# Extra warm-up matmuls on the tensor engine in the start-up section, around the input transposes and before the first projection

A Trainium2 kernel in raw Bass, reviewed for correctness before it was run.

## The reference

~~~python
import jax, jax.numpy as jnp
from jax import lax
import numpy as np
D_MODEL = 1024
BATCH = 1
SEQ = 256
DEPTH = 2
N_CONV_LAYERS = DEPTH // 2
N_ATTN_LAYERS = DEPTH - N_CONV_LAYERS
CONV_WIDTH = 3
HEAD_DIM = 64
N_HEADS = D_MODEL // HEAD_DIM
BRANCHES = ((128, 1), (512, 4), (2048, 16))
N_BRANCHES = len(BRANCHES)
Q_WIDTH = N_BRANCHES * N_HEADS * HEAD_DIM
D_FF = -(-8 * D_MODEL // (3 * 256)) * 256
ROPE_THETA = 10000.0
RMS_EPS = 1e-6
NEG_INF = -1e30
def rms_norm(x, g):
    xf = x.astype(jnp.float32)
    y = xf * lax.rsqrt(jnp.mean(xf * xf, axis=-1, keepdims=True) + RMS_EPS)
    return (y * g.astype(jnp.float32)).astype(x.dtype)
def rope(t, positions):
    half = HEAD_DIM // 2
    inv_freq = ROPE_THETA ** (-jnp.arange(half, dtype=jnp.float32) / half)
    ang = positions.astype(jnp.float32)[..., None] * inv_freq
    cos = jnp.cos(ang)[:, :, None, :]
    sin = jnp.sin(ang)[:, :, None, :]
    t1 = t[..., :half].astype(jnp.float32)
    t2 = t[..., half:].astype(jnp.float32)
    out = jnp.concatenate([t1 * cos - t2 * sin, t2 * cos + t1 * sin], axis=-1)
    return out.astype(t.dtype)
def short_conv_mixer(x, w_in, conv_w, w_out):
    b_gate, c_gate, h = jnp.split(x @ w_in, 3, axis=-1)
    u = c_gate * h
    rhs = conv_w[:, None, :].astype(u.dtype)
    conv = lax.conv_general_dilated(
        u, rhs, window_strides=(1,), padding=[(CONV_WIDTH - 1, 0)],
        dimension_numbers=("NWC", "WIO", "NWC"), feature_group_count=u.shape[-1])
    return (b_gate * conv) @ w_out
def swiglu(x, w_gate_up, w_down):
    g, u = jnp.split(x @ w_gate_up, 2, axis=-1)
    return (jax.nn.silu(g) * u) @ w_down
def dilated_branch(q, k, v, window, dilation):
    band = window // dilation
    B, S, H, Dh = q.shape
    chunk = dilation * band
    Sp = -(-S // chunk) * chunk
    nb = Sp // chunk
    pad = ((0, 0), (0, Sp - S), (0, 0), (0, 0))
    def to_blocks(t):
        t = jnp.pad(t, pad).reshape(B, nb, band, dilation, H, Dh)
        return t.transpose(0, 3, 4, 1, 2, 5)
    def with_prev(t):
        prev = jnp.pad(t, ((0, 0), (0, 0), (0, 0), (1, 0), (0, 0), (0, 0)))[:, :, :, :-1]
        return jnp.concatenate([prev, t], axis=4)
    qb = to_blocks(q * (HEAD_DIM ** -0.5))
    kk = with_prev(to_blocks(k))
    vv = with_prev(to_blocks(v))
    s = jnp.einsum("brhnqd,brhnkd->brhnqk", qb, kk).astype(jnp.float32)
    qi = jnp.arange(band)[:, None]
    kj = jnp.arange(2 * band)[None, :]
    dist = qi + band - kj
    in_band = (dist >= 0) & (dist <= band)
    has_prev = (kj >= band)[None] | (jnp.arange(nb)[:, None, None] > 0)
    mask = in_band[None] & has_prev
    s = jnp.where(mask, s, NEG_INF)
    m = jnp.max(s, axis=-1)
    p = jnp.exp(s - m[..., None])
    l = jnp.sum(p, axis=-1)
    o = jnp.einsum("brhnqk,brhnkd->brhnqd", p, vv.astype(jnp.float32)) / l[..., None]
    lse = m + jnp.log(l)
    o = o.transpose(0, 3, 4, 1, 2, 5).reshape(B, Sp, H, Dh)[:, :S]
    lse = lse.transpose(0, 3, 4, 1, 2).reshape(B, Sp, H)[:, :S]
    return o, lse
def dilated_attention_mixer(x, positions, k_sh, v_sh, w_q, w_o):
    B, S, _ = x.shape
    q = (x @ w_q).reshape(B, S, N_BRANCHES * N_HEADS, HEAD_DIM)
    q = rope(q, positions).reshape(B, S, N_BRANCHES, N_HEADS, HEAD_DIM)
    outs, lses = [], []
    for g, (window, dilation) in enumerate(BRANCHES):
        o, lse = dilated_branch(q[:, :, g], k_sh[:, :, g], v_sh[:, :, g], window, dilation)
        outs.append(o)
        lses.append(lse)
    wts = jax.nn.softmax(jnp.stack(lses, axis=0), axis=0)
    o = jnp.einsum("gbsh,gbshd->bshd", wts, jnp.stack(outs, axis=0))
    return o.astype(x.dtype).reshape(B, S, N_HEADS * HEAD_DIM) @ w_o
def shared_kv(h, positions, kv_norm, w_kv):
    B, S, _ = h.shape
    kv = (rms_norm(h, kv_norm) @ w_kv).reshape(B, S, 2, N_BRANCHES * N_HEADS, HEAD_DIM)
    k = rope(kv[:, :, 0], positions).reshape(B, S, N_BRANCHES, N_HEADS, HEAD_DIM)
    v = kv[:, :, 1].reshape(B, S, N_BRANCHES, N_HEADS, HEAD_DIM)
    return k, v
def first_inputs(seed: int = 0) -> dict:
    key = jax.random.key(seed)
    ks = jax.random.split(key, 20)
    f32 = jnp.float32
    def w(k, shape, fan_in):
        return jax.random.normal(k, shape, f32) * (fan_in ** -0.5)
    def gain(k, shape):
        return 1.0 + 0.05 * jax.random.normal(k, shape, f32)
    x = jax.random.normal(ks[0], (BATCH, SEQ, D_MODEL), f32)
    offset = jax.random.randint(ks[1], (BATCH, 1), 0, 4096, dtype=jnp.int32)
    positions = offset + jnp.arange(SEQ, dtype=jnp.int32)[None, :]
    nA, nB = N_CONV_LAYERS, N_ATTN_LAYERS
    return {
        "x": x,
        "positions": positions,
        "mix_norm_pre": gain(ks[2], (DEPTH, D_MODEL)),
        "mix_norm_post": gain(ks[3], (DEPTH, D_MODEL)),
        "ffn_norm_pre": gain(ks[4], (DEPTH, D_MODEL)),
        "ffn_norm_post": gain(ks[5], (DEPTH, D_MODEL)),
        "ffn_w_gate_up": w(ks[6], (DEPTH, D_MODEL, 2 * D_FF), D_MODEL),
        "ffn_w_down": w(ks[7], (DEPTH, D_FF, D_MODEL), D_FF),
        "conv_w_in": w(ks[8], (nA, D_MODEL, 3 * D_MODEL), D_MODEL),
        "conv_w": w(ks[9], (nA, CONV_WIDTH, D_MODEL), CONV_WIDTH),
        "conv_w_out": w(ks[10], (nA, D_MODEL, D_MODEL), D_MODEL),
        "kv_norm": gain(ks[11], (D_MODEL,)),
        "w_kv": w(ks[12], (D_MODEL, 2 * Q_WIDTH), D_MODEL),
        "w_q": w(ks[13], (nB, D_MODEL, Q_WIDTH), D_MODEL),
        "w_o": w(ks[14], (nB, N_HEADS * HEAD_DIM, D_MODEL), N_HEADS * HEAD_DIM),
    }
def first_block(x, positions, mix_norm_pre, mix_norm_post, ffn_norm_pre, ffn_norm_post,
              ffn_w_gate_up, ffn_w_down, conv_w_in, conv_w, conv_w_out,
              kv_norm, w_kv, w_q, w_o):
    h = x
    for layer in range(DEPTH):
        if layer == N_CONV_LAYERS:
            k_sh, v_sh = shared_kv(h, positions, kv_norm, w_kv)
        hn = rms_norm(h, mix_norm_pre[layer])
        if layer < N_CONV_LAYERS:
            y = short_conv_mixer(hn, conv_w_in[layer], conv_w[layer], conv_w_out[layer])
        else:
            j = layer - N_CONV_LAYERS
            y = dilated_attention_mixer(hn, positions, k_sh, v_sh, w_q[j], w_o[j])
        h = h + rms_norm(y, mix_norm_post[layer])
        f = swiglu(rms_norm(h, ffn_norm_pre[layer]), ffn_w_gate_up[layer], ffn_w_down[layer])
        h = h + rms_norm(f, ffn_norm_post[layer])
    return h
DEPTH_2 = 1
ATTN_HEADS = 8
HEAD_DIM_2 = D_MODEL // 16
ATTN_WIDTH = ATTN_HEADS * HEAD_DIM_2
ROPE_DIM = HEAD_DIM_2 // 4
ROPE_THETA_2 = 500000.0
MOBA_BLOCK = 256
MOBA_TOP_K = 3
QUERY_CHUNK = 64
POOL_WINDOWS = (2, 4, 8, 16)
POOL_GROUPS = len(POOL_WINDOWS)
POOL_WIDTH = D_MODEL // 2
POOL_GROUP_DIM = POOL_WIDTH // POOL_GROUPS
N_BRANCHES_2 = 2
IN_WIDTH = 3 * ATTN_WIDTH + POOL_WIDTH + N_BRANCHES_2 * D_MODEL
D_FF_2 = 2816
EPS = 1e-6
NEG_INF_2 = -1e30
def rmsnorm(x, g):
    xf = x.astype(jnp.float32)
    y = xf * lax.rsqrt(jnp.mean(xf * xf, axis=-1, keepdims=True) + EPS)
    return (y * g.astype(jnp.float32)).astype(x.dtype)
def apply_partial_rotary(x, positions):
    half = ROPE_DIM // 2
    inv_freq = ROPE_THETA_2 ** (-jnp.arange(half, dtype=jnp.float32) / half)
    ang = positions.astype(jnp.float32)[:, None] * inv_freq[None, :]
    cos = jnp.cos(ang).astype(x.dtype)
    sin = jnp.sin(ang).astype(x.dtype)
    x1 = x[..., :half]
    x2 = x[..., half:ROPE_DIM]
    return jnp.concatenate([x1 * cos - x2 * sin, x2 * cos + x1 * sin, x[..., ROPE_DIM:]], axis=-1)
def moba_attention(q, k, v):
    B, H, S, Dh = q.shape
    nb = -(-S // MOBA_BLOCK)
    pad = nb * MOBA_BLOCK - S
    k_p = jnp.pad(k, ((0, 0), (0, 0), (0, pad), (0, 0)))
    v_p = jnp.pad(v, ((0, 0), (0, 0), (0, pad), (0, 0)))
    k_blk = k_p.reshape(B, H, nb, MOBA_BLOCK, Dh)
    v_blk = v_p.reshape(B, H, nb, MOBA_BLOCK, Dh)
    k_mean = jnp.mean(k_blk.astype(jnp.float32), axis=3).astype(k.dtype)
    top_k = min(MOBA_TOP_K, nb)
    scale = Dh ** -0.5
    n_chunks = S // QUERY_CHUNK
    gather_blocks = jax.vmap(jax.vmap(lambda kb, idx: kb[idx]))
    def chunk(c):
        start = c * QUERY_CHUNK
        qc = lax.dynamic_slice_in_dim(q, start, QUERY_CHUNK, axis=2)
        q_pos = start + jnp.arange(QUERY_CHUNK)
        own = start // MOBA_BLOCK
        s_blk = jnp.einsum('bhqd,bhnd->bhqn', qc, k_mean).astype(jnp.float32)
        s_blk = jnp.where(jnp.arange(nb) < own, s_blk, -jnp.inf)
        _, sel = lax.top_k(s_blk, top_k)
        sel_valid = sel < own
        k_sel = gather_blocks(k_blk, sel)
        v_sel = gather_blocks(v_blk, sel)
        logit_sel = jnp.einsum('bhqd,bhqkld->bhqkl', qc, k_sel).astype(jnp.float32) * scale
        logit_sel = jnp.where(sel_valid[..., None], logit_sel, NEG_INF_2)
        k_own = lax.dynamic_index_in_dim(k_blk, own, axis=2, keepdims=False)
        v_own = lax.dynamic_index_in_dim(v_blk, own, axis=2, keepdims=False)
        logit_own = jnp.einsum('bhqd,bhld->bhql', qc, k_own).astype(jnp.float32) * scale
        k_pos_own = own * MOBA_BLOCK + jnp.arange(MOBA_BLOCK)
        logit_own = jnp.where(k_pos_own[None, :] <= q_pos[:, None], logit_own, NEG_INF_2)
        n_sel = top_k * MOBA_BLOCK
        logits = jnp.concatenate(
            [logit_sel.reshape(B, H, QUERY_CHUNK, n_sel), logit_own], axis=-1)
        p = jax.nn.softmax(logits, axis=-1).astype(v.dtype)
        p_sel = p[..., :n_sel].reshape(B, H, QUERY_CHUNK, top_k, MOBA_BLOCK)
        p_own = p[..., n_sel:]
        return (jnp.einsum('bhqkl,bhqkld->bhqd', p_sel, v_sel)
                + jnp.einsum('bhql,bhld->bhqd', p_own, v_own))
    outs = lax.map(chunk, jnp.arange(n_chunks))
    return outs.transpose(1, 2, 0, 3, 4).reshape(B, H, S, Dh)
def multiscale_pool_mixer(u, w_pool, pool_scale):
    B, S, _ = u.shape
    ug = u.reshape(B, S, POOL_GROUPS, POOL_GROUP_DIM).astype(jnp.float32)
    cs = jnp.cumsum(ug, axis=1)
    t = jnp.arange(S, dtype=jnp.float32)[None, :, None]
    groups = []
    for g, w in enumerate(POOL_WINDOWS):
        c = cs[:, :, g]
        c_prev = jnp.pad(c, ((0, 0), (w, 0), (0, 0)))[:, :S]
        count = jnp.minimum(t + 1.0, float(w))
        groups.append((c - c_prev) / count - ug[:, :, g])
    pooled = jnp.stack(groups, axis=2).astype(u.dtype)
    mixed = jnp.einsum('bsgc,gcd->bsgd', pooled, w_pool)
    return mixed.reshape(B, S, POOL_WIDTH) * pool_scale
def causal_depthwise_conv(u, w, b):
    S = u.shape[1]
    kw = w.shape[0]
    up = jnp.pad(u, ((0, 0), (kw - 1, 0), (0, 0)))
    out = up[:, 0:S] * w[0]
    for j in range(1, kw):
        out = out + up[:, j:j + S] * w[j]
    return out + b
def hybrid_layer(x, norm_mix_g, w_in, b_gate, q_norm_g, k_norm_g, w_pool, pool_scale,
                 w_branch_attn, w_branch_pool, w_out, norm_ffn_g, w_up, conv_w, conv_b, w_down):
    B, S, D = x.shape
    h = rmsnorm(x, norm_mix_g)
    proj = h @ w_in
    q, k, v, u_pool, gate_logits = jnp.split(
        proj, [ATTN_WIDTH, 2 * ATTN_WIDTH, 3 * ATTN_WIDTH, 3 * ATTN_WIDTH + POOL_WIDTH], axis=-1)
    def heads(t):
        return t.reshape(B, S, ATTN_HEADS, HEAD_DIM_2).transpose(0, 2, 1, 3)
    pos = jnp.arange(S)
    q = apply_partial_rotary(rmsnorm(heads(q), q_norm_g), pos)
    k = apply_partial_rotary(rmsnorm(heads(k), k_norm_g), pos)
    attn = moba_attention(q, k, heads(v)).transpose(0, 2, 1, 3).reshape(B, S, ATTN_WIDTH)
    pooled = multiscale_pool_mixer(u_pool, w_pool, pool_scale)
    gates = jax.nn.sigmoid(gate_logits + b_gate).reshape(B, S, N_BRANCHES_2, D)
    mixed = gates[:, :, 0] * (attn @ w_branch_attn) + gates[:, :, 1] * (pooled @ w_branch_pool)
    x = x + mixed @ w_out
    h2 = rmsnorm(x, norm_ffn_g)
    up = causal_depthwise_conv(h2 @ w_up, conv_w, conv_b)
    gate, val = jnp.split(up, 2, axis=-1)
    return x + (jax.nn.silu(gate) * val) @ w_down
def second_inputs(seed: int = 0) -> dict:
    key = jax.random.key(seed)
    ks = jax.random.split(key, 17)
    L = DEPTH_2
    f32 = jnp.float32
    def nrm(k, shape, scale):
        return jax.random.normal(k, shape, f32) * scale
    return {
        "x": nrm(ks[0], (BATCH, SEQ, D_MODEL), 1.0),
        "norm_mix_g": 1.0 + nrm(ks[1], (L, D_MODEL), 0.02),
        "w_in": nrm(ks[2], (L, D_MODEL, IN_WIDTH), D_MODEL ** -0.5),
        "b_gate": nrm(ks[3], (L, N_BRANCHES_2 * D_MODEL), 0.1),
        "q_norm_g": 1.0 + nrm(ks[4], (L, HEAD_DIM_2), 0.02),
        "k_norm_g": 1.0 + nrm(ks[5], (L, HEAD_DIM_2), 0.02),
        "w_pool": nrm(ks[6], (L, POOL_GROUPS, POOL_GROUP_DIM, POOL_GROUP_DIM), POOL_GROUP_DIM ** -0.5),
        "pool_scale": 1.0 + nrm(ks[7], (L, POOL_WIDTH), 0.1),
        "w_branch_attn": nrm(ks[8], (L, ATTN_WIDTH, D_MODEL), ATTN_WIDTH ** -0.5),
        "w_branch_pool": nrm(ks[9], (L, POOL_WIDTH, D_MODEL), POOL_WIDTH ** -0.5),
        "w_out": nrm(ks[10], (L, D_MODEL, D_MODEL), D_MODEL ** -0.5),
        "norm_ffn_g": 1.0 + nrm(ks[11], (L, D_MODEL), 0.02),
        "w_up": nrm(ks[12], (L, D_MODEL, 2 * D_FF_2), D_MODEL ** -0.5),
        "conv_w": nrm(ks[13], (L, CONV_WIDTH, 2 * D_FF_2), CONV_WIDTH ** -0.5),
        "conv_b": nrm(ks[14], (L, 2 * D_FF_2), 0.02),
        "w_down": nrm(ks[15], (L, D_FF_2, D_MODEL), D_FF_2 ** -0.5),
    }
def second_block(x, norm_mix_g, w_in, b_gate, q_norm_g, k_norm_g, w_pool, pool_scale,
              w_branch_attn, w_branch_pool, w_out, norm_ffn_g, w_up, conv_w, conv_b, w_down):
    for l in range(DEPTH_2):
        x = hybrid_layer(x, norm_mix_g[l], w_in[l], b_gate[l], q_norm_g[l], k_norm_g[l],
                         w_pool[l], pool_scale[l], w_branch_attn[l], w_branch_pool[l], w_out[l],
                         norm_ffn_g[l], w_up[l], conv_w[l], conv_b[l], w_down[l])
    return x
def setup_inputs(seed=0):
    out = dict(first_inputs(seed))
    for name, value in second_inputs(seed + 1).items():
        if name != "x":
            out[name + "_2"] = value
    return out
def reference(
    x, positions, mix_norm_pre, mix_norm_post, ffn_norm_pre, ffn_norm_post, ffn_w_gate_up,
    ffn_w_down, conv_w_in, conv_w, conv_w_out, kv_norm, w_kv, w_q, w_o, norm_mix_g_2, w_in_2,
    b_gate_2, q_norm_g_2, k_norm_g_2, w_pool_2, pool_scale_2, w_branch_attn_2, w_branch_pool_2,
    w_out_2, norm_ffn_g_2, w_up_2, conv_w_2, conv_b_2, w_down_2,
):
    x = first_block(
        x, positions, mix_norm_pre, mix_norm_post, ffn_norm_pre, ffn_norm_post, ffn_w_gate_up,
        ffn_w_down, conv_w_in, conv_w, conv_w_out, kv_norm, w_kv, w_q, w_o,
    )
    return second_block(
        x, norm_mix_g_2, w_in_2, b_gate_2, q_norm_g_2, k_norm_g_2, w_pool_2, pool_scale_2,
        w_branch_attn_2, w_branch_pool_2, w_out_2, norm_ffn_g_2, w_up_2, conv_w_2, conv_b_2,
        w_down_2,
    )
_drawn_inputs = setup_inputs
def setup_inputs(seed=0):
    import zlib
    import numpy as np
    out = dict(_drawn_inputs(seed))
    spreads = {}
    factors = {'norm_mix_g_2': 8.0,
     'b_gate_2': 6.418,
     'q_norm_g_2': 8.0,
     'k_norm_g_2': 8.0,
     'pool_scale_2': 2.897,
     'norm_ffn_g_2': 7.173,
     'conv_b_2': 7.83}
    for name, (base, spread) in spreads.items():
        noise = np.random.default_rng([zlib.crc32(name.encode()), seed]).standard_normal(out[name].shape)
        drawn = base * np.exp(spread * noise) if base else spread * noise
        out[name] = __import__('jax').numpy.asarray(drawn.astype(out[name].dtype))
    for name, factor in factors.items():
        out[name] = (out[name] * factor).astype(out[name].dtype)
    return out
~~~

## The kernel before

This version passed the check below.

Parts that the change does not touch are left out, as marked.

~~~python
from contextlib import ExitStack
import numpy as np
import concourse.bass as bass
from concourse import mybir
F32 = mybir.dt.float32
F32R = mybir.dt.float32r
BF16 = mybir.dt.bfloat16
I32 = mybir.dt.int32
ALU = mybir.AluOpType
ACT = mybir.ActivationFunctionType
AX = mybir.AxisListType
ds = bass.ds
P = 128
D = 1024
T = 256
KD = D // P
DFF = 2816
KF = DFF // P
HD = 64
QW = 3 * D
AW = 512
EPS = 1e-6
NEG = -1e30
QSCALE = HD ** -0.5
BRANCHES = ((128, 1), (512, 4), (2048, 16))
POOL_WINDOWS = (2, 4, 8, 16)
DOWN_KT = (6, 6, 5, 5)
DOWN_K0 = (0, 6, 12, 17)
PI_SAFE = 3.1415925
TWO_PI_PARTS = (6.28125, 0.0019340515136718750, 1.2556659146e-6)
ROUND = 12582912.0
VECS = [[("mix_norm_pre", 16), ("conv_w", 24)],
# ... lines 33 to 55 left out
def build(nc, a, out):
# ... lines 57 to 59 left out
    with ctx:
        ctx.enter_context(nc.sbuf_tensor("arena", [P, free // 4 - 16], F32))
# ... lines 62 to 71 left out
        def sem(name):
            return ctx.enter_context(nc.semaphore(name))
        SLOT = 3072
# ... lines 75 to 93 left out
        ident = at("ident", [P, P], F32)
        ones = at("ones", [P, P], F32)
        cos = at("cos", [P, T], F32)
        sin = at("sin", [P, T], F32)
# ... lines 98 to 151 left out
        ps = ctx.enter_context(nc.psum_tensor("ps", [P, 8, 512], F32))
# ... lines 153 to 214 left out
        TOTAL = len(chunk_at)
# ... lines 216 to 309 left out
        BY_TOKEN = ((0, 0), (0, 1), (1, 0), (1, 1))
        BY_HALF = ((0, 0), (1, 0), (0, 1), (1, 1))
        Y_ORDER = {1: BY_TOKEN, 2: BY_HALF, 3: BY_TOKEN, 4: BY_HALF, 5: BY_HALF, 6: BY_HALF}
        Y_BANK = {1: ((4, 6), (5, 7)), 2: ((6, 2), (7, 3)), 3: ((0, 2), (1, 3)), 4: ((6, 2), (7, 3)),
                  5: ((3, 0), (7, 4)), 6: ((4, 6), (5, 7))}
        SQUARE_BANK = {1: (2, 1), 2: (0, 1), 3: (4, 6), 4: (0, 1)}
        TURN_BANK = {1: ((2, 3), (4, 6)), 2: ((4, 5), (6, 7)), 3: ((4, 5), (6, 7)), 4: ((4, 5), (6, 7))}
        PAIR_TURN = {5: ((1, 5), (2, 6))}
        ROW_BANK = {0: 6, 2: 7, 4: 7, 5: 7}
        ROW_INDEX = {0: 0, 2: 1, 4: 2, 5: 3}
# ... lines 320 to 397 left out
        N_CONST = 16 * (sum(len(g) for g in VECS[1:]) + 3)
        TILE_BANK_0, V_BANK = (0, 1, 2, 3, 4, 5), (0, 1)
        S_AT = 3 * 512
        O_AT = 7 * 512 + 256
        ROPES, TURNS = 3 * 8, 2
        HEADS, PAIRS = 16, 8
        PAIR_S, PAIR_O = (4, 6), 5
# ... lines 405 to 461 left out
                        sp.dma_start(dst[:], a[src]).then_inc(hybrid_in, 16)
                    for w, src in enumerate(("q_norm_g_2", "k_norm_g_2")):
                        sp.dma_start(g_qk[:, w, :], a[src].broadcast_to([P, HD])).then_inc(hybrid_in, 16)
                if ph.name == "qkv":
                    for j in range(3):
                        load(ph, j, 0)
                    with sp.Fori(1, ph.count // 4) as i:
                        for j in range(3):
                            load(ph, j, i)
                elif ph.loops:
                    run(sp, ph, lambda j, i: load(ph, j, i))
                else:
                    for l in range(2 if ph is phases[0] else 0, ph.count):
                        if ph.name == "conv_out" and l == 2:
                            load_post(1)
                        load(ph, l % 4, l // 4)
            for n, (t, half) in enumerate(Y_ORDER[6]):
                sp.wait_ge(out_set, n + 1)
                sp.dma_start(out[0, t * P:(t + 1) * P, half * 512:(half + 1) * 512], h[:, t, half_cols(half)])\
                    .then_inc(out_stored, 16)
            sp.wait_ge(out_stored, 4 * 16)
        @block.tensor
        def _(pe):
            def ready(ph, j, i, bank=True):
                pe.wait_ge(lo_ready, ph.n2(j, i) + 2)
                n = ph.n0 + j + (4 * i if isinstance(i, int) else 0)
                if bank and (used[n] > 0 or not isinstance(i, int)):
                    pe.wait_ge(emptied[n % 4], used[n] if isinstance(i, int) else i + used[n])
            def feature_major(ph, j, hi, lo, bank=None, kt=None, k0=0, signal=True, tile=None, middle=None):
                s = (ph.n0 + j) % 4
                bank = s if bank is None else bank
                wh, wl = slot(w_hi, s, ph), slot(w_lo, s, ph)
                kt = ph.kt if kt is None else kt
                for m in range(ph.cols // P):
                    if m == 1 and middle:
                        middle()
                    c, o = slice(m * P, (m + 1) * P), ps[:, bank, m * T:(m + 1) * T]
                    for k in range(kt):
                        if tile and m == 0:
                            tile(k)
                        low = lo[k // 4][:, k % 4, :] if isinstance(lo, list) else lo[:, k, :]
                        nc.tensor.matmul(o, wh[:, k0 + k, c], hi[:, k, :], start=(k == 0), stop=False)
                        nc.tensor.matmul(o, wh[:, k0 + k, c], low, start=False, stop=False)
                        ins = nc.tensor.matmul(o, wl[:, k0 + k, c], hi[:, k, :], start=False, stop=(k == kt - 1))
                if signal:
                    ins.then_inc(product_done, 1)
            def feature_major_first(ph, j, hi, lo, bi):
                s = (ph.n0 + j) % 4
                wh, wl = slot(w_hi, s, ph), slot(w_lo, s, ph)
                outs = [(slice(m * P, (m + 1) * P), ps[:, s, m * T:(m + 1) * T]) for m in range(2)]
                for part in range(2):
                    k0, k1 = ph.part(j, part)
                    pe.wait_ge(hi_ready, ph.n2(j, 0) + part + 1)
                    for k in range(k0, k1):
                        pe.wait_ge(norm_hi, norm_count(bi, 0, 0, k))
                        for m, (c, o) in enumerate(outs):
                            nc.tensor.matmul(o, wh[:, k, c], hi[:, k, :], start=(k == 0 and m == 0), stop=False,
                                             skip_group_check=True)
                    for k in range(k0, k1):
                        pe.wait_ge(norm_split, norm_count(bi, 0, 0, k))
                        for c, o in outs:
                            nc.tensor.matmul(o, wh[:, k, c], lo[:, k, :], start=False, stop=False, skip_group_check=True)
                    pe.wait_ge(lo_ready, ph.n2(j, 0) + part + 1)
                    for k in range(k0, k1):
                        for c, o in outs:
                            ins = nc.tensor.matmul(o, wl[:, k, c], hi[:, k, :], start=False, stop=(k == KD - 1),
                                                   skip_group_check=True)
                ins.then_inc(product_done, 1)
            def feature_part(ph, j, hi, lo, bi, k0, k1):
                s = (ph.n0 + j) % 4
                wh, wl = slot(w_hi, s, ph), slot(w_lo, s, ph)
                for k in range(k0, k1):
                    pe.wait_ge(norm_split, norm_count(bi, 0, 0, k))
                    for m in range(2):
                        c, o = slice(m * P, (m + 1) * P), ps[:, s, m * T:(m + 1) * T]
                        flags = dict(stop=(k == KD - 1), skip_group_check=True)
                        nc.tensor.matmul(o, wh[:, k, c], hi[:, k, :], start=(k == 0 and m == 0), **flags)
                        nc.tensor.matmul(o, wh[:, k, c], lo[:, k, :], start=False, **flags)
                        ins = nc.tensor.matmul(o, wl[:, k, c], hi[:, k, :], start=False, **flags)
                return ins
            def tokens(ph, j, t, ks, bank, hi, lo, k0=0, first=False, last=False, tile=None):
                s = (ph.n0 + j) % 4
                wh, wl = slot(w_hi, s, ph, j % 4), slot(w_lo, s, ph, j % 4)
                o = ps[:, bank, 0:ph.cols]
                for k in ks:
                    if tile:
                        tile(k0 + k)
                    low = lo[(k0 + k) // 4][:, (k0 + k) % 4, tok(t)] if isinstance(lo, list) else lo[:, k0 + k, tok(t)]
                    high = hi[:, k0 + k, tok(t)]
                    flags = dict(stop=(last and k == ks[-1]), skip_group_check=True)
                    nc.tensor.matmul(o, high, wh[:, k, :], start=(first and k == ks[0]), **flags)
                    nc.tensor.matmul(o, high, wl[:, k, :], start=False, **flags)
                    ins = nc.tensor.matmul(o, low, wh[:, k, :], start=False, **flags)
                return ins
            def tokens_high(ph, j, t, ks, bank, hi, bi, k0=0):
                s = (ph.n0 + j) % 4
                wh, wl = slot(w_hi, s, ph, j % 4), slot(w_lo, s, ph, j % 4)
                o = ps[:, bank, 0:ph.cols]
                for k in ks:
                    pe.wait_ge(norm_hi, norm_count(bi, t, 0, k0 + k))
                    nc.tensor.matmul(o, hi[:, k0 + k, tok(t)], wh[:, k, :], start=(k0 + k == 0), stop=False,
                                     skip_group_check=True)
                    nc.tensor.matmul(o, hi[:, k0 + k, tok(t)], wl[:, k, :], start=False, stop=False,
                                     skip_group_check=True)
            def tokens_hi_weights(ph, j, t, ks, bank, hi, lo, bi, r, k0=0, between=None):
                wh, o = slot(w_hi, (ph.n0 + j) % 4, ph, j % 4), ps[:, bank, 0:ph.cols]
                pe.wait_ge(hi_ready, ph.n2(j, 0) + 2)
                for k in ks:
                    pe.wait_ge(norm_hi, norm_count(bi, t, r, k0 + k))
                    nc.tensor.matmul(o, hi[:, k0 + k, tok(t)], wh[:, k, :], start=(k0 + k == 0), stop=False,
                                     skip_group_check=True)
                if between:
                    between()
                for k in ks:
                    pe.wait_ge(norm_split, norm_count(bi, t, r, k0 + k))
                    nc.tensor.matmul(o, lo[:, k0 + k, tok(t)], wh[:, k, :], start=False, stop=False,
                                     skip_group_check=True)
            def tokens_lo_weights(ph, j, t, ks, bank, hi, k0=0):
                wl, o = slot(w_lo, (ph.n0 + j) % 4, ph, j % 4), ps[:, bank, 0:ph.cols]
                pe.wait_ge(lo_ready, ph.n2(j, 0) + 2)
                for k in ks:
                    ins = nc.tensor.matmul(o, hi[:, k0 + k, tok(t)], wl[:, k, :], start=False, stop=(k == ks[-1]),
                                           skip_group_check=True)
                return ins
            def tokens_low(ph, j, t, ks, bank, lo, bi, k0=0):
                s = (ph.n0 + j) % 4
                wh = slot(w_hi, s, ph, j % 4)
                o = ps[:, bank, 0:ph.cols]
                for k in ks:
                    pe.wait_ge(norm_split, norm_count(bi, t, 0, k0 + k))
                    ins = nc.tensor.matmul(o, lo[:, k0 + k, tok(t)], wh[:, k, :], start=False, stop=(k0 + k == KD - 1),
                                           skip_group_check=True)
                return ins
            def turn_x(bi, t, half):
                pe.wait_ge(h_set, h_count(bi, t, half))
                bank = TURN_BANK[bi][t][half]
                for k in range(4):
                    c = half * 512 + k * P
                    ins = nc.tensor.transpose(ps[:, bank, k * P:(k + 1) * P], h[:, t, c:c + P], ident[:])
                ins.then_inc(x_turned, 1)
            def turn_x_pairs(bi, half):
                pe.wait_ge(h_set, h_count(bi, 1, half))
                for k in range(4):
                    for t in range(2):
                        c, c0 = half * 512 + k * P, k % 2 * T + t * P
                        ins = nc.tensor.transpose(ps[:, PAIR_TURN[bi][half][k // 2], c0:c0 + P], h[:, t, c:c + P],
                                                  ident[:])
                ins.then_inc(x_turned, 1)
            def row(bi):
                pe.wait_ge(consts_set, 1)
                pe.wait_ge(diag_set, ROW_INDEX[bi] + 1)
                for t in range(2):
                    ins = nc.tensor.matmul(ps[:, ROW_BANK[bi], t * P:(t + 1) * P], ones[:], diag[bi][:, t, :], start=True,
                                           stop=True, skip_group_check=True)
                ins.then_inc(row_done, 1)
            def turn_pair(ph, u, p, guard=True):
                pe.wait_ge(mid_done, 2 * u + (2 * pair0[ph.name] + 2))
                if guard:
                    pe.wait_ge(mid_split, u + (unit0[ph.name] - 1))
                for m in range(2):
                    for t in range(2):
                        c0 = m * T + t * P
                        ins = nc.tensor.transpose(ps[:, 4 + p, c0:c0 + P], mid_t[:, p, t, m * P:(m + 1) * P], ident[:])
                ins.then_inc(act_turned, 1)
            def token_major(ph, j, t, bank, hi, lo, signal=0, tile=None, done=product_done, parity=False):
                s = (ph.n0 + j) % 4
                wh, wl = slot(w_hi, s, ph), slot(w_lo, s, ph)
                o = ps[:, bank, 0:384]
                for k in range(KD):
                    if tile:
                        tile(k)
                    if parity:
                        high, low = by_parity(hi[:, k, :])[:, t, :], by_parity(lo[:, k, :])[:, t, :]
                    else:
                        high, low = hi[:, k, tok(t)], lo[:, k, tok(t)]
                    nc.tensor.matmul(o, high, wh[:, k, :], start=(k == 0), stop=False)
                    nc.tensor.matmul(o, high, wl[:, k, :], start=False, stop=False)
                    ins = nc.tensor.matmul(o, low, wh[:, k, :], start=False, stop=(k == KD - 1))
                if signal:
                    ins.then_inc(done, signal)
            def tile_in(bi, t, r):
                return lambda k: pe.wait_ge(norm_split, norm_count(bi, t, r, k))
            def turn_vectors(g, bank):
                n, c = sum(r for _, r in VECS[g]), sum(r for q in VECS[:g] for _, r in q)
                return nc.tensor.transpose(ps[:, bank, c:c + n], vec_rows[0:n, g, :], ident[0:n, 0:n])
            pe.wait_ge(consts_set, 1)
            for _ in range(8):
                nc.tensor.matmul(ps[:, 7, 0:P], ones[:], ones[:], start=True, stop=True, skip_group_check=True)
            pe.wait_ge(ident_in, 16)
            for k in range(KD):
                if k % 4 == 0:
                    pe.wait_ge(x_in if k == 0 else x_rest_in, 2 * 16)
                for t in range(2):
                    c = (k % 2 * 2 + t) * P
                    ins = nc.tensor.transpose(ps[:, 4 + k // 2, c:c + P], h[:, t, k * P:(k + 1) * P], ident[:])
                if k % 2 == 1:
                    ins.then_inc(turned_in, 1)
                if k == 1:
                    pe.wait_ge(gain_in, len(VECS[0]) * 16)
                    turn_vectors(0, 3).then_inc(turned_in, 1)
            def turn_probs(src, at_, n):
                for kt in range(2):
                    for g in range(n):
                        for qt in range(kt, 2):
                            s0 = g * P if qt == 0 else n * P + g * 256 + kt * P
                            d0 = at_ + (g * 256 + qt * P if kt == 0 else n * 256 + g * P)
                            ins = nc.tensor.transpose(flat[:, d0:d0 + P], src[:, s0:s0 + P], ident[:])
                ins.then_inc(prob_turned, 1)
            def turn_parity():
                pe.wait_ge(col_set, 2 * 2 + 2)
                for t in range(2):
                    for c in range(2):
                        ins = nc.tensor.matmul(ps[t * HD:t * HD + HD, 7, T + c:T + c + 1], by_parity(ident[:])[:, c, :], rcol[:, t:t + 1],
                                               start=True, stop=True, skip_group_check=True)
                ins.then_inc(parity_turned, 1)
            def feature_tile(ph, j, g, bank, both):
                s = (ph.n0 + j) % 4
                wh, wl = slot(w_hi, s, ph), slot(w_lo, s, ph)
                c, o = tok(g), ps[:, bank, :].rearrange("p (w t) -> p w t", w=2)
                for k in range(KD):
                    x = both[:, :, k * T:(k + 1) * T]
                    nc.tensor.matmul(o, wh[:, k, c], x, start=(k == 0), stop=False, skip_group_check=True)
                    ins = nc.tensor.matmul(o[:, 0, :], wl[:, k, c], x[:, 0, :], start=False, stop=(k == KD - 1),
                                           skip_group_check=True)
                return ins
            def attn_step(i, project, attend):
                ph, q = by_name["qkv"], i - 1
                first = isinstance(i, int) and i == 0
                tail = isinstance(i, int) and i == 8
                second = isinstance(i, int) and i == 1
                banks = TILE_BANK_0
                def score():
                    if isinstance(i, int) and i == 1:
                        pe.wait_ge(v_stored, 1)
                    pe.wait_ge(roped, q * 3 + 3)
                    for qt in range(2):
                        for g in range(3):
                            k = slice(0, T) if g == 0 else tok(qt)
                            for hh in range(2):
                                f = slice(hh * HD, (hh + 1) * HD)
                                o0 = S_AT + hh * 1024 + qt * 512 + (0, 256, 384)[g]
                                ins = nc.tensor.matmul(flat[:, o0:o0 + k.stop - k.start], qkT[f, g, tok(qt)], qkT[f, 3 + g, k],
                                                       start=True, stop=True, skip_group_check=True)
                                if (qt, g) == (1, 2):
                                    ins.then_inc(scored, 1)
                def turn_p():
                    pe.wait_ge(max_set, q * 2 + 2)
                    if not (isinstance(i, int) and i == 1):
                        pe.wait_ge(o_stored, q)
                    for hh in range(2):
                        pe.wait_ge(prob_set, q * 2 + (hh + 1))
                        for qt in range(2):
                            for block in range(4):
                                s0, d0 = hh * 1024 + qt * 512 + block * P, S_AT + hh * 1024 + block * T + qt * P
                                ins = nc.tensor.transpose(flat[:, d0:d0 + P], prob[:, s0:s0 + P], ident[:])
                    ins.then_inc(prob_turned, 1)
                def value(q):
                    pe.wait_ge(prob_stored, q + 1)
                    pe.wait_ge(v_stored, q + 1)
                    for g in range(3):
                        for kt in range(2):
                            for hh in range(2):
                                f = slice(hh * HD, (hh + 1) * HD)
                                p0 = hh * 1024 + ((kt * T) if g == 0 else (g + 1) * T + kt * P)
                                o0 = O_AT if g == 0 else O_AT + kt * P
                                w = T if g == 0 else P
                                ins = nc.tensor.matmul(flat[f, o0:o0 + w], v_tok[:, kt, g * P + hh * HD:g * P + (hh + 1) * HD],
                                                       prob[:, p0:p0 + w], start=(g == 0 and kt == 0), stop=(g == 2),
                                                       skip_group_check=True)
                    ins.then_inc(head_done, 1)
                def turn_raw(w):
                    pe.wait_ge(raw_copied, 3 + w)
                    for t in range(2):
                        for g in range(3):
                            c = (w * 3 + g) * T + t * P
                            ins = nc.tensor.transpose(flat[:, c:c + P], qk_raw[:, 2 * w + t, g * P:(g + 1) * P], ident[:])
                    ins.then_inc(qk_turned, 1)
                def project_tile(m):
                    j, g, bank = m // 3, m % 3, m % 3
                    if g == 0:
                        ready(ph, j, i, bank=False)
                    if m >= 3:
                        pe.wait_ge(qk_summed_up, i * 6 + (m - 8))
                    elif second:
                        pe.wait_ge(roped, m + 1)
                    elif m == 2:
                        pe.wait_ge(qk_summed_up, i * 6 - 6)
                    else:
                        pe.wait_ge(v_stored if m else va_stored, i)
                    ins = feature_tile(ph, j, g, bank, x_both if j else m_both)
                    ins.then_inc(product_done if g == 2 else tile_done, 1)
                def value_tile(t):
                    if t == 0:
                        ready(ph, 2, i, bank=False)
                    pe.wait_ge(qk_summed_up, i * 6 + (t - 2))
                    if t == 0:
                        token_major(ph, 2, 0, V_BANK[0], x_hi, x_lo, signal=1, done=tile_done, parity=True)
                    else:
                        token_major(ph, 2, 1, V_BANK[1], x_hi, x_lo, signal=2, parity=True)
                def out_tiles(j, t, ks, first=False, last=False):
                    return tokens(by_name["w_o"], j, t, ks, Y_BANK[3][t][j % 2], m_hi, m_lo, k0=j // 2 * 4, first=first,
                                  last=last)
                if first:
                    ready(ph, 0, i, bank=False)
                    tokens_high(ph, 0, 0, range(KD), banks[0], m_hi, 2)
                    turn_x(2, 1, 0)
                    tokens_low(ph, 0, 0, range(4), banks[0], m_lo, 2)
                    turn_x(2, 1, 1)
                    tokens_low(ph, 0, 0, range(4, KD), banks[0], m_lo, 2).then_inc(tile_done, 1)
                    tokens_hi_weights(ph, 1, 0, range(KD), banks[2], x_hi, x_lo, 2, 1)
                    tokens_lo_weights(ph, 1, 0, range(KD), banks[2], x_hi).then_inc(tile_done, 1)
                    tokens_high(ph, 0, 1, range(KD), banks[1], m_hi, 2)
                    tokens_low(ph, 0, 1, range(KD), banks[1], m_lo, 2).then_inc(product_done, 1)
                    token_major(ph, 1, 1, banks[3], x_hi, x_lo, signal=1, tile=tile_in(2, 1, 1))
                    ready(ph, 2, i, bank=False)
                    row(2)
                    turn_parity()
                    turn_raw(0)
                    turn_raw(1)
                    token_major(ph, 2, 0, banks[4], x_hi, x_lo, signal=1, done=tile_done, parity=True)
                    token_major(ph, 2, 1, banks[5], x_hi, x_lo, signal=2, parity=True)
                elif tail:
                    value(q - 1)
                    score()
                    w = by_name["w_o"]
                    pe.wait_ge(o_split, 6)
                    pe.wait_ge(v_stored, 8)
                    pe.wait_ge(qk_summed_up, 6 * 7)
                    pe.wait_ge(lo_ready, w.n2(0, 0) + 2)
                    out_tiles(0, 0, range(4), first=True)
                    out_tiles(0, 1, range(4), first=True).then_inc(product_done, 1)
                    pe.wait_ge(lo_ready, w.n2(2, 0) + 1)
                    out_tiles(2, 0, range(2))
                    turn_p()
                    out_tiles(1, 0, range(4), first=True)
                    value(q)
                else:
                    if second:
                        project_tile(0)
                        score()
                        project_tile(1)
                    else:
                        value(q - 1)
                        score()
                        project_tile(0)
                        project_tile(1)
                    project_tile(2)
                    project_tile(3)
                    turn_p()
                    project_tile(4)
                    project_tile(5)
                    value_tile(0)
                    value_tile(1)
            def hybrid_turn(r):
                bk = qk_chunk(r) % 4
                pe.wait_ge(roped, ROPES + r + 1)
                for t in range(2):
                    for w in range(2):
                        ins = nc.tensor.transpose(ps[:, bk + 4 * t, w * P:(w + 1) * P], qk[:, t, w * P:(w + 1) * P],
                                                  ident[:])
                ins.then_inc(qk_turned, 1)
            def pair_scores(r):
                if r > 0:
                    pe.wait_ge(prob_stored, PAIRS + 2 * r)
                for qt in range(2):
                    c, w = tok(qt), P * (qt + 1)
                    for hh in range(2):
                        f = slice(hh * HD, (hh + 1) * HD)
                        ins = nc.tensor.matmul(ps[:, PAIR_S[hh], qt * P:qt * P + w], qk2[f, 0, r, c], qk2[f, 1, r, 0:w],
                                               start=True, stop=True, skip_group_check=True)
                        if qt == 1:
                            ins.then_inc(scored, 1)
            def pair_turn(r):
                for hh in range(2):
                    pe.wait_ge(prob_set, HEADS + 2 * r + hh + 1)
                    turn_probs(prob2[:, hh], PAIR_S[hh] * 512, 1)
            def pair_values(r):
                pe.wait_ge(prob_stored, PAIRS + 2 * r + 2)
                if r > 0:
                    pe.wait_ge(o_split, 8 + r)
                for kt in range(2):
                    for hh in range(2):
                        f = slice(hh * HD, (hh + 1) * HD)
                        ins = nc.tensor.matmul(ps[f, PAIR_O, kt * P:T], v2[:, kt, r, f],
                                               probT2[:, hh, kt * T:kt * T + T - kt * P], start=(kt == 0),
                                               stop=(kt == 1), skip_group_check=True)
                        if kt == 1:
                            ins.then_inc(head_done, 1)
            def pool_part(ph, j):
                ready(ph, j, 0)
                feature_major(ph, j, p_hi, p_lo, bank=4 + (ph.n0 + j) % 4, kt=4, k0=4, signal=False)
            def tiles_of(count, per):
                return lambda k: pe.wait_ge(mid_split, count + k // per + 1)
            def row_and_vectors():
                row(0)
                pe.wait_ge(const_in, N_CONST)
                for g in range(1, len(VECS)):
                    ins = turn_vectors(g, 5)
                ins.then_inc(turned_in, 1)
            def emit(ph):
                name = ph.name
# ... lines 863 to 2028 left out
        def _(pool):
            step = Chain(pool, p_seq)
            nc.gpsimd.memset(ones[:], 1.0).then_inc(consts_set, 1)
            nc.gpsimd.memset(small[:], EPS).then_inc(consts_set, 1)
            def hidden_low(hi, lo, u, k0, half):
# ... lines 2034 to 2044 left out
            def pool_windows():
                W = T + 16
# ... lines 2047 to 2108 left out
_INS = ["x", "positions", "mix_norm_pre", "mix_norm_post", "ffn_norm_pre", "ffn_norm_post", "ffn_w_gate_up",
# ... lines 2110 to 2112 left out
def kernel(**inputs):
# ... lines 2114 to 2119 left out
    for name, value in given.items():
        arrays[f"in_{name}"] = value
        args[name] = nc.dram_tensor(f"in_{name}", value.shape, mybir.dt.from_np(value.dtype),
                                    kind="ExternalInput").ap()
    out = nc.dram_tensor("out", (1, T, D), F32, kind="ExternalOutput").ap()
# ... lines 2125 to 2128 left out
~~~

## The change

The tensor engine's clock drops when the array is idle, and after the input transposes it waits for the first split operands and weights. The change issues seven further 128x128 matmuls of `ones` by `ones` once the transposes have been queued, so that the array stays busy until the first real products. The results are scratch, and they go to the same PSUM columns that the existing eight warm-up matmuls use.

~~~diff
--- before.py
+++ after.py
@@ -658,8 +658,10 @@
                     ins.then_inc(turned_in, 1)
                 if k == 1:
                     pe.wait_ge(gain_in, len(VECS[0]) * 16)
                     turn_vectors(0, 3).then_inc(turned_in, 1)
+            for _ in range(7):
+                nc.tensor.matmul(ps[:, 7, 0:P], ones[:], ones[:], start=True, stop=True, skip_group_check=True)
             def turn_probs(src, at_, n):
                 for kt in range(2):
                     for g in range(n):
                         for qt in range(kt, 2):
~~~

## The check

The check is the build for the chip, then a run in the instruction-level simulator with its race detector on. The run must end, and the outputs must be finite and agree with the reference within bounds. The ways it can end:

A. it passes
B. a data race: two accesses to the same memory (SBUF, PSUM or DRAM) that nothing orders, a PSUM bank conflict among them
C. a semaphore race: a wait that different increments can meet, or an increment or clear that is not ordered with a wait and can change what the wait sees
D. deadlock or hang: instructions wait on each other for ever, whether the build finds the cycle, the simulator stops, or the run times out
E. NaN or inf turns up in an output or on the way
F. wrong values: finite, but they differ from the reference by more than the check allows
G. a read of memory that was never written or still holds another tile's data, or an access out of bounds
H. the build refuses the kernel: no space, an operand or instruction that the hardware rules do not allow, or a check of the builder such as low-precision accumulation
I. the chip stops the program with an error

## The review, before the run

**Destination of the new matmuls.** The new loop writes `ps[:, 7, 0:P]` with `start=True`, so each pass overwrites bank 7, columns 0 to 127, on all 128 partitions. The older warm-up loop uses the same columns, but it stands before the input transposes. That position makes it safe: everything it leaves is overwritten later by the same in-order engine.

**What bank 7 holds at the new place.** The transposes write `ps[:, 4 + k // 2, c:c + P]` with `c = (k % 2 * 2 + t) * P`.
- k=0,1 go to bank 4, k=2,3 to bank 5, and k=4,5 to bank 6.
- k=6 goes to bank 7: t=0 at columns 0:128, t=1 at 128:256.
- k=7 goes to bank 7: t=0 at 256:384, t=1 at 384:512.

Columns 0:128 of bank 7 therefore hold the transposed input for features 768 to 895 of tokens 0 to 127. That is live data, and the new loop writes exactly there.

**Who reads it and what orders the read.** The transposes only reach the rest of the kernel by being evacuated from PSUM by another engine. `turned_in` publishes them, with increments at k=1, after `turn_vectors(0, 3)`, and at k=3, 5 and 7. The fifth releases bank 7.

The new matmuls come after that fifth increment in PE program order. Between `ins.then_inc(turned_in, 1)` at k=7 and the loop there is no `pe.wait_ge`. The last PE waits are `x_rest_in` at k=4 and `gain_in` at k=1, and neither says anything about a PSUM reader. The new matmuls also increment nothing.

The read of bank 7 and the seven writes are unordered in both directions. The evacuating code is not shown, but it must read after the transpose. Only a PE wait on its completion before the loop could protect it, and there is none.

**Can hidden code close this?** A reader released by a later PE signal, such as `row_done`, would be ordered after the overwrite and would read 128.0, the sum of 128 ones. That would be wrong values instead. It is unlikely, since `feature_major_first` waits on `norm_hi` and `norm_split` per k, so the split operands are produced from the transposes before any product. An evacuation waiting on `turned_in` is the natural form.

**Bank rule.** Even with disjoint columns, the PE writing bank 7 while Vector or Scalar reads the same bank and quadrants would collide. The Trainium skill's PSUM page says to guard by bank and quadrant and not by address. Reads of k=6, t=1 and of k=7 are thus exposed too.

**Checked and found safe.**
- `ones` is written before `consts_set` reaches 1, and the PE has already waited for it.
- Shapes and dtype match the existing warm-up: 128x128 F32 into 128 columns of one bank.
- `start=True, stop=True` leaves no open accumulation group; `skip_group_check=True` matches the older loop.
- No semaphore count changes, so no wait gains or loses an increment and no deadlock appears.
- `turn_vectors(0, 3)` writes bank 3, which is untouched. `row(0)` writes bank 6, also untouched.
- PE write against PE write in bank 7 is in program order, as it already was.
- The values are finite, 128.0, so no NaN arises.

**Least trust.** The line `nc.tensor.matmul(ps[:, 7, 0:P], ones[:], ones[:], ...)` in its new position. With the detector off, the likely outcome would be wrong values, because the PE overwrites the k=6 tile straight after the transposes, before or during the evacuation. With the detector on, the unordered write and read should be reported first.

Chances: A 2%, B 90%, C 1%, D 0.5%, E 0.5%, F 4%, G 1%, H 0.5%, I 0.5%.

Forecast: B

## The result

The version failed with a data race.

~~~text
PsumBankConflict: PSUM bank conflict (core 0): Activation READ(ps) and the earlier PE WRITE(ps) both use PSUM bank 7, partitions 0-31, and nothing orders them: the earlier instruction is PE instruction #32 and engine Activation is only synchronized with PE instructions through #25. Two engines may not access one 2048-byte PSUM bank within the same 32-partition quadrant at the same time, reads included and whether or not their bytes overlap (here partitions 0-127 on PE and 0-127 on Activation): the bank is one single-ported RAM per partition and the hardware does not arbitrate. On trn2 the NEFF runs to completion and NRT reports TRAINIUM_NC_ERROR_TYPE_PSUM_COLLISION (NRT_EXEC_COMPLETED_WITH_ERR, code 1004), a colliding read can return corrupted data and a colliding Activation or DVE write is mostly dropped; measured for every pairing of a PE write, an Activation read or write and a DVE read or write in one block, clean across quadrants and across banks. Order the two with a semaphore wait, or put them on different banks. (neuron-cc's scheduler fences such pairs, in a pass concourse does not run; Tile serializes the accesses to each PSUM bank.)
Prior Instruction I-1009 :  PE Matmult out=[dt.float32@ps_set+3584:[[4096, 128], [1, 128]]] in=[dt.float32@ones_64_set:[[128, 128], [1, 128]], dt.float32@ones_64_set:[[128, 128], [1, 128]]] start_tensor_calc=True stop_tensor_calc=True tile_size=(128, 128) tile_position=(0, 0) 
Current Instruction I-6403 : ACT Activation wait:S[turned_in]>=5 out=[dt.float32r@x_both_54_set+1536:[[4096, 128], [1, 256]]] in=[dt.float32@ps_set+3584:[[4096, 128], [1, 256]], 0, dt.float32@vec_67_set+6:[[308, 128], [1, 1]], 0] func=ActivationFunctionType.Identity  update:S[norm_hi]++1
~~~

## The repair

A later version passed the same check. Against the failing version:

~~~diff
--- before.py
+++ after.py
@@ -654,19 +654,19 @@
                 for t in range(2):
                     c = (k % 2 * 2 + t) * P
                     ins = nc.tensor.transpose(ps[:, 4 + k // 2, c:c + P], h[:, t, k * P:(k + 1) * P], ident[:])
                 if k % 2 == 1:
                     ins.then_inc(turned_in, 1)
                 if k == 1:
                     pe.wait_ge(gain_in, len(VECS[0]) * 16)
                     turn_vectors(0, 3).then_inc(turned_in, 1)
             for _ in range(7):
-                nc.tensor.matmul(ps[:, 7, 0:P], ones[:], ones[:], start=True, stop=True, skip_group_check=True)
+                nc.tensor.matmul(ps[:, 2, 0:P], ones[:], ones[:], start=True, stop=True, skip_group_check=True)
             def turn_probs(src, at_, n):
                 for kt in range(2):
                     for g in range(n):
                         for qt in range(kt, 2):
                             s0 = g * P if qt == 0 else n * P + g * 256 + kt * P
                             d0 = at_ + (g * 256 + qt * P if kt == 0 else n * 256 + g * P)
                             ins = nc.tensor.transpose(flat[:, d0:d0 + P], src[:, s0:s0 + P], ident[:])
                 ins.then_inc(prob_turned, 1)
             def turn_parity():
~~~

## Why

**The fault.** The added loop sits after the input transposes and writes scratch into a bank that already holds live data:

`nc.tensor.matmul(ps[:, 7, 0:P], ones[:], ones[:], start=True, stop=True, skip_group_check=True)`

The transposes go to `ps[:, 4 + k // 2, c:c + P]` with `c = (k % 2 * 2 + t) * P`. For k=6 that is bank 7, columns 0:128 (t=0) and 128:256 (t=1). For k=7 it is bank 7, columns 256:512.

**What releases the reader.** The PE increments `turned_in` at k=1, after `turn_vectors(0, 3)`, and at k=3, 5 and 7. The fifth increment is on the last transpose of k=7. The tool shows the reader with `wait:S[turned_in]>=5`.

**Who the reader is.** Its input starts at `ps_set+3584`, and 3584 = 7 * 512, so it is bank 7, column 0. It reads 256 columns, which are the two k=6 transposes. Its output at `x_both_54_set+1536` agrees, since 1536 = 6 * 256.

**Why nothing orders the two.** After the fifth increment the PE runs into the loop with no wait on any reader of bank 7. The new matmuls increment no semaphore, and the reader's wait on `turned_in` covers nothing after the fifth increment.

The tool's numbers fit a count of PE matmuls and transposes from 1:
- 8 warm-up matmuls, 16 input transposes and 1 vector transpose make 25.
- #25 is then the last transpose, the one that carries the fifth increment.
- The seven new matmuls are #26 to #32, so #32 is the last of them.

The wait covers PE work through #25 and nothing after. That waits and other sequencer instructions are left out of the numbering is an inference from this fit.

The bytes overlap as well as the bank: the matmul writes columns 0 to 127, and the activation reads 0 to 255. The tile for tokens 0 to 127 of k=6 can be replaced by 128.0, the sum of 128 ones. The older loop uses the same columns safely, because it precedes the transposes on the in-order PE.

**The repair.** One line changes: `ps[:, 7, 0:P]` becomes `ps[:, 2, 0:P]`. The loop, its place and its count of seven stay, and no semaphore changes.

In the start-up code shown, bank 2 holds nothing. The vector transpose uses bank 3 and the input transposes use banks 4 to 7. A later product in bank 2 is written by the same PE in program order. In the product helpers shown, its first matmul carries `start=True`, which clears the bank's written bits, so the scratch does not enter a sum.

This cures the fault: the scratch now shares no bank with the waiting input, so both the collision and the overwrite of the k=6 data are gone. The later version passed the same check.

**Not settled.** Most of the ACT and DVE code is left out, so the freedom of bank 2 from other readers rests on the passing run. No run shows what values the failing version would have produced. No timing shows whether the extra matmuls keep the clock up.

## On a chip

It would very likely do harm on a chip. The Trainium skill's PSUM page says that a PE write and a ScalarE read in one bank and quadrant at once raise a collision error (status 1004) and that the colliding read mostly gets wrong data. By the code, an activation that starts after a new matmul has landed would read 128.0 in its first 128 columns in place of the transposed input, even without a collision.

## The review in hindsight

The review was right. The deciding step was to work out the transposes' destinations and see that k=6 lands in "Columns 0:128 of bank 7", then to count five increments of `turned_in` and find no `pe.wait_ge` between the fifth and the new loop.

It also explained why the identical earlier loop is harmless: everything that loop leaves is overwritten later by the same in-order engine. That closed the most tempting argument for safety, that the line is a copy of a proven one.

The evacuating code is left out, and the review still predicted its form: "An evacuation waiting on `turned_in` is the natural form." The tool confirms it with `wait:S[turned_in]>=5` on an Activation read of bank 7. The alternative, a reader released by a later PE signal, was weighed and called unlikely, with F at 4%. No real flaw shows.

## What to carry to other kernels

When scratch or warm-up work is copied to a later point in a program, list again what its destination holds at that point; the same line can be dead space before a producer and live data after it. In PSUM, check the whole bank and quadrant, since a PE write and a read by another engine conflict there even on disjoint columns. A semaphore increment covers at most the instructions up to the one that carries it, so check that writes by the same engine after the last increment that the reader waits for either wait on the reader or go to a bank and quadrant that hold no live data and that no other engine may touch meanwhile.
